# A change to a kernel

A Trainium2 kernel in raw Bass for eight cores. Each change is traced through the code before it is run; then its result is given, and at the end why.

## The inputs

From the reference program:

~~~python
D_MODEL = 1024
BATCH = 8
SEQ = 2048
DEPTH = 2
DEC_BATCH = 128
DEC_SEQ = 8
PAST_LEN = 16384
PAGE_SIZE = 128
MIX_WIDTH = D_MODEL
POOL_WIDTH = MIX_WIDTH // 2
CONV_WIDTH = MIX_WIDTH - POOL_WIDTH
POOL_WINDOWS = (2, 4, 8, 16)
N_POOL_GROUPS = len(POOL_WINDOWS)
POOL_GC = POOL_WIDTH // N_POOL_GROUPS
POOL_BUF = max(POOL_WINDOWS) - 1
CONV_K = 3
CONV_BUF = CONV_K - 1
N_CONV_HEADS = 8
D_FF = 4 * D_MODEL
PLE_DIM = 256
IN_COLS = POOL_WIDTH + 3 * CONV_WIDTH
EPS = 1e-6
kernel_name = "hybrid_pool_shortconv_decoder_step"
def setup_inputs(seed: int = 0) -> dict:
    key = jax.random.key(seed)
    ks = jax.random.split(key, 24)
    n = lambda k, s, sc=1.0: jax.random.normal(k, s, jnp.float32) * sc
    return {
        "x_prompt": n(ks[0], (BATCH, SEQ, D_MODEL)),
        "x_sample": n(ks[1], (DEC_BATCH, DEC_SEQ, D_MODEL)),
        "state_pool": n(ks[2], (DEPTH, DEC_BATCH, POOL_BUF, POOL_WIDTH)),
        "state_conv": n(ks[3], (DEPTH, DEC_BATCH, CONV_BUF, CONV_WIDTH)),
        "p_prompt": n(ks[4], (DEPTH, BATCH, SEQ, PLE_DIM)),
        "p_sample": n(ks[5], (DEPTH, DEC_BATCH, DEC_SEQ, PLE_DIM)),
        "norm_mix": 1.0 + n(ks[6], (DEPTH, D_MODEL), 0.05),
        "w_in": n(ks[7], (DEPTH, D_MODEL, IN_COLS), D_MODEL ** -0.5),
        "pool_w": n(ks[8], (DEPTH, N_POOL_GROUPS, POOL_GC, POOL_GC), POOL_GC ** -0.5),
        "pool_scale": 1.0 + n(ks[9], (DEPTH, POOL_WIDTH), 0.1),
        "conv_w": n(ks[10], (DEPTH, CONV_K, CONV_WIDTH), CONV_K ** -0.5),
        "conv_b": n(ks[11], (DEPTH, CONV_WIDTH), 0.02),
        "w_out": n(ks[12], (DEPTH, MIX_WIDTH, D_MODEL), MIX_WIDTH ** -0.5),
        "norm_mlp": 1.0 + n(ks[13], (DEPTH, D_MODEL), 0.05),
        "w_up": n(ks[14], (DEPTH, D_MODEL, D_FF), D_MODEL ** -0.5),
        "w_down": n(ks[15], (DEPTH, D_FF, D_MODEL), D_FF ** -0.5),
        "norm_ple": 1.0 + n(ks[16], (DEPTH, D_MODEL), 0.05),
        "w_ple_gate": n(ks[17], (DEPTH, D_MODEL, D_MODEL), D_MODEL ** -0.5),
        "w_ple_proj": n(ks[18], (DEPTH, PLE_DIM, D_MODEL), PLE_DIM ** -0.5),
        "norm_f": 1.0 + n(ks[19], (D_MODEL,), 0.05),
    }
~~~

## The kernel

This version passes the check below. Parts that the changes do not touch are left out, as marked.

~~~python
import numpy as np
from contextlib import ExitStack
import concourse.bass as bass
import concourse.mybir as mybir
from concourse.bass_utils import run_bass_kernel_spmd
F32 = mybir.dt.float32
BF16 = mybir.dt.bfloat16
AF = mybir.ActivationFunctionType
ALU = mybir.AluOpType
NCORES = 8
D = 1024
KT = 8
SEQ = 2048
NS = 128
NSEQ = 16
DSEQ = 8
DEPTH = 2
DFF = 4096
PLE = 256
EPS = 1e-6
POOL_BUF = 15
CONV_BUF = 2
HE = POOL_BUF + 1
ER = POOL_BUF + DSEQ
CR = CONV_BUF + DSEQ
TW = [512, 512, 512, 512, 128]
TOFF = [0, 512, 1024, 1536, 2048]
NTOK = SEQ + NS
NT = 5
SMP = 4
NSLOT = 9
V_NMIX, V_NMLP, V_NPLE, V_NF, V_PSC, V_CW, V_CB = 0, 16, 32, 48, 56, 64, 88
NVEC = 96
class Ch:
    def __init__(self, name):
        self.name = name
        self.count = 0
        self.sem = None
class Buf:
    __slots__ = ("w", "r", "arena")
    def __init__(self, arena=False):
        self.w = {}
        self.r = {}
        self.arena = arena
def _merge(dst, src):
    for c, v in src.items():
        if dst.get(c, 0) < v:
            dst[c] = v
class Prog:
    ENGS = ["pe", "act", "dve", "pool", "sp"]
    def __init__(self):
        self.engs = {n: Ch(n) for n in self.ENGS}
        self.progs = {n: [] for n in self.ENGS}
        self.waited = {n: {} for n in self.ENGS}
        self.chans = []
        self.barrier = {}
        self.arena_bufs = []
    def chan(self, name):
        c = Ch(name)
        self.chans.append(c)
        return c
    def abuf(self):
        b = Buf(arena=True)
        self.arena_bufs.append(b)
        return b
    def stage_barrier(self):
        for b in self.arena_bufs:
            _merge(self.barrier, b.w)
            _merge(self.barrier, b.r)
    def op(self, eng, fn, reads=(), writes=(), signal=True, chan=None):
        need = {}
        for b in reads:
            _merge(need, b.w)
        for b in writes:
            _merge(need, b.w)
            _merge(need, b.r)
            if b.arena:
                _merge(need, self.barrier)
        waits = []
        wd = self.waited[eng]
        pe_ch = self.engs["pe"]
        for c, v in need.items():
            if eng == "pe" and c is pe_ch:
                continue
            if wd.get(c, 0) < v:
                waits.append((c, v))
                wd[c] = v
        if chan is not None:
            chan.count += 16
            tok = {chan: chan.count}
            sig = (chan, 16)
        else:
            ch = self.engs[eng]
            tok = {ch: ch.count + 1}
            if signal:
                ch.count += 1
                sig = (ch, 1)
            else:
                sig = None
        self.progs[eng].append((waits, fn, sig))
        for b in reads:
            _merge(b.r, tok)
        for b in writes:
            b.w = dict(tok)
            b.r = {}
        return tok
class Agenda:
    def __init__(self):
        self.now = 0.0
        self.items = []
        self.n = 0
    def after(self, ahead, fn):
        self.n += 1
        self.items.append((self.now + ahead, self.n, fn))
    def advance(self, by):
        to = self.now + by
        while self.items:
            it = min(self.items, key=lambda z: (z[0], z[1]))
            if it[0] > to:
                break
            self.items.remove(it)
            self.now = it[0]
            it[2]()
        self.now = to
    def drain(self):
        while self.items:
            it = min(self.items, key=lambda z: (z[0], z[1]))
            self.items.remove(it)
            self.now = max(self.now, it[0])
            it[2]()
def build():
    nc = bass.Bass("TRN2", target_bir_lowering=False)
    dt_in = lambda name, shape: nc.dram_tensor(name, shape, F32, kind="ExternalInput").ap()
    dt_out = lambda name, shape: nc.dram_tensor(name, shape, F32, kind="ExternalOutput").ap()
# ... lines 135 to 153 left out
    P = Prog()
    A = Agenda()
    es = ExitStack()
    with es:
        sb = lambda name, shape, dt: es.enter_context(nc.sbuf_tensor(name, shape, dt))
        h = [sb(f"h{t}", [128, KT, TW[t]], F32) for t in range(NT)]
        xn = [sb(f"xn{t}", [128, KT, TW[t]], BF16) for t in range(NT)]
        fm_all = sb("fm", [128, KT * NTOK], BF16)
        fm = [fm_all[:, KT * TOFF[t]:KT * (TOFF[t] + TW[t])].rearrange("p (k n) -> p k n", k=KT) for t in range(NT)]
        ring = sb("ring", [128, NSLOT, KT * 256], BF16)
        pE = sb("pE", [128, 2176], F32)
# ... lines 165 to 167 left out
        EH = sb("EH", [128, 4, NSEQ * POOL_BUF], F32)
        CVH = sb("CVH", [128, DEPTH, 4, NSEQ * CONV_BUF], F32)
# ... lines 170 to 172 left out
        vec = sb("vec", [128, NVEC], F32)
        ones = sb("ones", [128, 128], BF16)
        invcnt = sb("invcnt", [128, 16], F32)
        pwb = sb("pwb", [128, 4, 128], BF16)
        sqs = sb("sqs", [128, KT, NS], BF16)
        arena = sb("arena", [128, 2600], F32)
        psum = [es.enter_context(nc.psum_tensor(f"ps{i}", [128, 512], F32)) for i in range(8)]
        af = lambda off, n: arena[:, off:off + n]
        E_T = [pE[:, i * 528:(i + 1) * 528] for i in range(4)]
        T_T = [af(0, 528), af(528, 528)]
        CV_T = [af(1056, 516), af(1572, 516)]
        Z_T = af(2088, 512)
        R_T = [af(0, 512), af(512, 512), af(1024, 512), af(1536, 512)]
        G_T = [af(0, 512), af(512, 512)]
        TMP_T = [af(1024, 512), af(1536, 512)]
        yt = [fm_all[:, i * 8192:(i + 1) * 8192].bitcast(F32).rearrange("p (k n) -> p k n", k=KT) for i in range(2)]
        hB = [[Buf() for _ in range(NT)] for _ in range(KT)]
        xnB = [[Buf() for _ in range(NT)] for _ in range(KT)]
        fmB = [[Buf() for _ in range(NT)] for _ in range(KT)]
        psB = [Buf() for _ in range(8)]
        slotB = [Buf() for _ in range(NSLOT)]
        lateB = [Buf() for _ in range(4)]
        by_col = [False] * NSLOT
        foldB = [Buf() for _ in range(4)]
        sqfB = [[Buf(), Buf()] for _ in range(3)]
        sqaB = [Buf() for _ in range(2)]
        sqf_free = [0, 1, 2]
        sq_bufs = [(sqf[:, i, :].bitcast(BF16)[:, j * 512:j * 512 + 512], sqfB[i][j:j + 1], i + 3 * j) for j in range(2) for i in range(3)]
        sq_bufs += [(fm[t][:, k, :], [fmB[k][t]], 6 + 2 * t + k) for t in (2, 3) for k in (2, 3)]
        sqsB = [Buf() for _ in range(KT)]
        EHB, vecB, onesB, invB, pwbB = [Buf() for _ in range(4)], Buf(), Buf(), Buf(), Buf()
        CVHB = [[Buf() for _ in range(4)] for _ in range(DEPTH)]
        carryEB = [Buf() for _ in range(4)]
        carryCVB = [Buf() for _ in range(4)]
        carrySB = [Buf() for _ in range(4)]
        EB = [P.abuf() for _ in range(4)]
        EhB = [P.abuf() for _ in range(4)]
        TB = [P.abuf() for _ in range(2)]
        CVB = [P.abuf() for _ in range(2)]
        CVhB = [P.abuf() for _ in range(2)]
        ZB = P.abuf()
        RB = [P.abuf() for _ in range(4)]
        GB = [P.abuf() for _ in range(2)]
        TMPB = [P.abuf() for _ in range(2)]
        pTB = P.abuf()
        ytB = [[Buf() for _ in range(KT)] for _ in range(2)]
        st = dict(bank=0, tmp=0, sq=0, sqa=0, norm=0, r=0, g=0, e=0, cv=0, x=0)
        reserved = set()
        def rot(key, n):
            i = st[key]
            st[key] = (i + 1) % n
            return i
        def next_bank():
            while True:
                b = rot("bank", 8)
                if b not in reserved:
                    return b
        ring_ch = [P.chan(f"ring{i}") for i in range(NSLOT)]
        late_ch = [P.chan(f"late{i}") for i in range(4)]
        x_ch = [P.chan(f"x{i}") for i in range(14)]
        misc_ch = [P.chan(f"mi{i}") for i in range(3)]
        eh_ch, pw_ch, p_ch = P.chan("eh"), P.chan("pw"), P.chan("p")
        st_ch = [P.chan(f"st{i}") for i in range(4)]
        y_ch = [P.chan(f"y{i}") for i in range(4)]
        def vcol(c):
            return vec[:, c:c + 1]
        wq = []
        for l in range(DEPTH):
            for half in range(2):
                wq += [w_in[l, part * 2 + half] for part in (0, 2, 3, 1)]
            wq += [w_out[l, i] for i in range(4)]
            for q in range(4):
                wq += [w_up[l, q * 4 + i] for i in range(4)] + [w_down[l, q * 4 + i] for i in range(4)]
            wq += [w_ple[l]] + [w_gate[l, i] for i in range(4)]
        ws = dict(issued=0, taken=0, free=[True] * NSLOT, slot={}, limit=4)
        w_in_at = {i for i, w in enumerate(wq) if w.shape[0] == 2}
        def first_blocks():
            for cc in range(2):
                for i in range(4):
                    o = slice(cc * KT * 128, (cc + 1) * KT * 128)
                    P.op("pool", lambda e, i=i, cc=cc, o=o: e.dma_start(out=ring[:, i, o], in_=wq[i][cc]),
                         reads=[hB[1][0]] if i + cc == 0 else [], writes=[lateB[i] if cc else slotB[i]], chan=(late_ch if cc else ring_ch)[i])
            for i in range(4):
                ws["slot"][i] = i
                ws["free"][i] = False
                by_col[i] = True
            ws["issued"] = 4
        def ws_pump():
            while ws["issued"] < min(ws["limit"], len(wq)) and any(ws["free"]):
                i = ws["issued"]
                s_ = ws["free"].index(True)
                ws["slot"][i] = s_
                by_col[s_] = i in w_in_at
                if by_col[s_]:
                    dst, src = ring[:, s_, :].rearrange("p (c n) -> p c n", c=2), wq[i].rearrange("c p n -> p c n")
                else:
                    dst, src = ring[:, s_, :], wq[i].rearrange("p a b -> p (a b)")
                P.op("pool", lambda e, dst=dst, src=src: e.dma_start(out=dst, in_=src),
                     writes=[slotB[s_]] + lateB[s_:s_ + 1], chan=ring_ch[s_])
                ws["free"][s_] = False
                ws["issued"] += 1
        def ws_more(limit):
            ws["limit"] = limit
            ws_pump()
        def ws_take():
            i = ws["taken"]
            ws["taken"] += 1
            assert i < ws["issued"], "weight block not yet issued"
            return ws["slot"][i]
        def ws_free(s_):
            ws["free"][s_] = True
            ws_pump()
        def wcol(s_, cc, k):
            o = (cc * KT + k) * 128 if by_col[s_] else k * 256 + cc * 128
            return ring[:, s_, o:o + 128]
        def mm(b, o, w, lhs, lB, rhs, rB, start, stop):
            P.op("pe", lambda e: e.matmul(psum[b][:, o:o + w], lhsT=lhs, rhs=rhs, start=start, stop=stop),
                 reads=lB + rB, writes=[psB[b]], signal=stop)
        held = set()
        xn_is = [None] * NT
        def sB(s_, cc):
            return [slotB[s_]] + (lateB[s_:s_ + 1] if cc else [])
        def proj(s_, cc, act, actB, t, want=None, also=(), part=None):
            assert want is None or xn_is[t] == want, "activations not yet normalized"
            lo, tw = part or (0, TW[t])
            b = next_bank()
            for k in range(KT):
                mm(b, 0, tw, wcol(s_, cc, k), sB(s_, cc) + list(also), act[t][:, k, lo:lo + tw], [actB[k][t]], k == 0, k == KT - 1)
            return b
        def step(t, n=KT, part=None):
            A.advance(n * ((part[1] if part else TW[t]) / 2400.0 + 0.0025))
        def load_x(t, parts=2, after=()):
            src = x_s if t == SMP else x_p[t]
            n = KT // parts
            for i in range(parts):
                ks = slice(i * n, i * n + n)
                P.op("sp", lambda e, src=src, t=t, ks=ks: e.dma_start(out=h[t][:, ks, :], in_=src[:, ks, :]),
                     reads=list(after), writes=[hB[k][t] for k in range(i * n, i * n + n)], chan=x_ch[rot("x", 14)])
        P.op("pool", lambda e: e.memset(ones[:], 1.0), writes=[onesB])
        P.op("act", lambda e: e.activation(out=sqs[:, 0, 0:1], in_=ones[:, 0:1], func=AF.Square), reads=[onesB], writes=[sqsB[0]])
        P.op("sp", lambda e: e.dma_start(out=vec[:], in_=vecs), writes=[vecB], chan=misc_ch[0])
        load_x(0, 4)
        for i in range(16):
            P.op("pool", lambda e, i=i: e.memset(invcnt[:, i:i + 1], 1.0 / (i + 1)), writes=[invB])
        first_blocks()
        load_x(SMP, 1, after=[slotB[3]])
        load_x(1, 4)
        P.op("sp", lambda e: e.dma_start(out=EH[:], in_=sp_in[0]), writes=EHB, chan=eh_ch)
        P.op("sp", lambda e: e.dma_start(out=CVH[:], in_=sc_in), writes=CVHB[0] + CVHB[1], chan=misc_ch[1])
        for t in range(2, 4):
            load_x(t)
        stage = fm_all[:, KT * TOFF[3] + 6 * 512:KT * TOFF[3] + 8 * 512].bitcast(F32)
        P.op("sp", lambda e: e.dma_start(out=stage, in_=pool_w[0].rearrange("p a b -> p (a b)")), writes=[fmB[6][3], fmB[7][3]], chan=pw_ch)
        class Norm:
            def __init__(self, t, gbase, dst, dstB, extra=(), gathered=False, part=None, head=None):
                self.t, self.gbase, self.dst, self.dstB, self.extra = t, gbase, dst, dstB, list(extra)
                self.lo, self.tw = part or (0, TW[t])
                self.head, self.waiting, self.rooted = head, [], False
                self.b = None
                self.done = 0
                self.gathered = gathered and t != SMP
            def square(self, k, eng="act"):
                t, lo, tw = self.t, self.lo, self.tw
                if t == SMP:
                    q = (sqs[:, k, :], [sqsB[k]], 20 + k)
                else:
                    q = self.buffer()
                assert q[2] not in held, "squares not yet summed"
                held.add(q[2])
                if eng == "act":
                    P.op("act", lambda e: e.activation(out=q[0][:, 0:tw], in_=h[t][:, k, lo:lo + tw], func=AF.Square),
                         reads=[hB[k][t]], writes=q[1])
                else:
                    P.op("dve", lambda e: e.tensor_tensor(out=q[0], in0=h[t][:, k, :], in1=h[t][:, k, :], op=ALU.mult),
                         reads=[hB[k][t]], writes=q[1])
                return q
            def buffer(self):
                if not self.gathered:
                    return sq_bufs[rot("sq", len(sq_bufs))]
                i = sqf_free.pop(0)
                return (sqf[:, i, :], sqfB[i], i)
            def gather(self, k, q):
                if k == 0:
                    self.acc = q
                    return None
                acc = self.acc
                o = acc
                if k == KT - 1:
                    i = rot("sqa", 2)
                    o = (sqa[:, i, :], [sqaB[i]], 30 + i)
                P.op("pool", lambda e: e.tensor_tensor(out=o[0], in0=acc[0], in1=q[0], op=ALU.add),
                     reads=acc[1] + q[1], writes=o[1])
                for z in [q] + ([acc] if k == KT - 1 else []):
                    held.discard(z[2])
                    sqf_free.append(z[2])
                return o
            def stat(self, q):
                tw = self.tw
                if self.b is None:
                    self.b = next_bank()
                    reserved.add(self.b)
                n = 1 if self.gathered else KT
                b, first, last = self.b, self.done == 0, self.done == n - 1
                held.discard(q[2])
                self.done += 1
                P.op("pe", lambda e: e.matmul(psum[b][:, 0:tw], lhsT=ones[:], rhs=q[0][:, 0:tw], start=first, stop=last),
                     reads=q[1] + [onesB], writes=[psB[b]])
                if last and self.head is None:
                    self.finish()
                return last
            def finish(self):
                self.ln()
                for n in self.waiting:
                    n.ln()
                self.exp()
                for n in self.waiting:
                    n.exp()
                self.rooted = True
            def ln(self):
                b, tw = self.b, self.tw
                P.op("act", lambda e: e.activation(out=psum[b][:, 0:tw], in_=psum[b][:, 0:tw], func=AF.Ln, scale=1.0 / D, bias=EPS),
                     reads=[psB[b]], writes=[psB[b]])
            def exp(self):
                b, tw = self.b, self.tw
                P.op("act", lambda e: e.activation(out=psum[b][:, 0:tw], in_=psum[b][:, 0:tw], func=AF.Exp, scale=-0.5),
                     reads=[psB[b]], writes=[psB[b]])
            def apply(self, k):
                t, lo, tw, b = self.t, self.lo, self.tw, self.b
                P.op("dve", lambda e: e.scalar_tensor_tensor(out=self.dst[:, k, lo:lo + tw], in0=h[t][:, k, lo:lo + tw], scalar=vcol(self.gbase + k),
                                                             in1=psum[b][:, 0:tw], op0=ALU.mult, op1=ALU.mult),
                     reads=[hB[k][t], psB[b], vecB], writes=[self.dstB[k]] + self.extra)
                if k == KT - 1:
                    A.after(9.0, lambda: reserved.discard(b))
                if k == KT - 1 and self.dst is xn[t]:
                    xn_is[t] = self.gbase
            def squares(self, lo=0, hi=KT):
                if lo == 0:
                    self.qs = []
                self.qs += [self.square(k) for k in range(lo, hi)]
            def sums(self, lo=0, hi=KT):
                for q in self.qs[lo:hi]:
                    self.stat(q)
            def applies(self):
                for k in range(KT):
                    self.apply(k)
            def whole(self, engs=("act", "dve"), fill=(0, 0, 0, 0)):
                for k in range(0, KT, 2):
                    qs = [self.square(k + i, engs[i]) for i in range(2)]
                    for q in qs:
                        self.stat(q)
                    warm(fill[k // 2])
                for k in range(KT):
                    self.apply(k)
            def follow(self, k, wait, lag, pace, then=None, gap=1.5, glag=8.7):
                def apply(i):
                    self.apply(i)
                    if i + 1 == KT and then is not None:
                        then()
                def square():
                    q = self.square(k)
                    if self.gathered:
                        A.after(0.3, lambda: add(q))
                    else:
                        A.after(lag, lambda: later(q))
                def add(q):
                    o = self.gather(k, q)
                    if k == KT - 1:
                        A.after(glag, lambda: later(o))
                def applies(gap):
                    for i in range(KT):
                        A.after(gap + i * pace, lambda i=i: apply(i))
                def later(q):
                    if self.stat(q):
                        if self.head is not None:
                            assert not self.head.rooted
                            self.head.waiting.append(self)
                            self.head_applies = applies
                            return
                        applies(gap)
                        for n in self.waiting:
                            n.head_applies(gap + KT * pace)
                A.after(wait, square)
        def to_xn(t, gbase, gathered=False):
            return Norm(t, gbase, xn[t], [xnB[k][t] for k in range(KT)], gathered=gathered)
        def warm(n):
            b = next_bank()
            for i in range(n):
                P.op("pe", lambda e: e.matmul(psum[b][:, 0:128], lhsT=ones[:], rhs=ones[:], start=True, stop=True),
                     reads=[onesB], writes=[psB[b]], signal=i == n - 1)
        def lead(slots, cc, t, order=None):
            banks = [next_bank() for _ in slots]
            for i, k in order or [(i, k) for k in range(KT) for i in range(len(slots))]:
                s_, b = slots[i], banks[i]
                mm(b, 0, TW[t], wcol(s_, cc, k), sB(s_, cc), xn[t][:, k, :], [xnB[k][t]], k == 0, k == KT - 1)
            return banks
        def arrival():
            order = []
            for k in range(KT):
                order += [(0, k), (1, k)]
                if k >= 2:
                    order += [(2, i) for i in (range(3) if k == 2 else [k])]
            return order + [(3, k) for k in range(KT)]
        def u_unit(l, s_, g, t, b=None):
            b_given = b
            smp = t == SMP
            tw = TW[t]
            i = rot("e", 4)
            E = E_T[i]
# ... lines 481 to 545 left out
        def conv_units(l, sc, sv, sbb, j, t, windows, b=None, b2=None, b3=None, defer=False):
# ... lines 547 to 550 left out
            CV = CV_T[i]
# ... lines 552 to 558 left out
            else:
                if t == 0:
                    P.op("pool", lambda e: e.memset(CV[:, 0:CONV_BUF], 0.0), writes=[CVhB[i]])
                else:
                    P.op("pool", lambda e: e.tensor_copy(out=CV[:, 0:CONV_BUF], in_=carryCV[:, j, :]), reads=[carryCVB[j]], writes=[CVhB[i]])
                n = CONV_BUF + tw
                tok = lambda T, o: T[:, o:o + tw]
                flat = lambda T: T
            if b is None:
                b = proj(sc, j % 2, xn, xnB, t, V_NMIX + l * 8)
            P.op("act", lambda e: e.activation(out=tok(CV, CONV_BUF), in_=flat(psum[b][:, 0:tw]), func=AF.Copy), reads=[psB[b]], writes=[CVB[i]])
            if b_given is None:
                step(t)
            if b2 is None:
                b2 = proj(sv, j % 2, xn, xnB, t, V_NMIX + l * 8)
            P.op("dve", lambda e: e.tensor_tensor(out=tok(CV, CONV_BUF), in0=tok(CV, CONV_BUF), in1=flat(psum[b2][:, 0:tw]), op=ALU.mult),
                 reads=[CVB[i], psB[b2]], writes=[CVB[i]])
            if smp:
                P.op("pool", lambda e: e.tensor_copy(out=hist, in_=cv3[:, :, DSEQ:CR]), reads=[CVB[i]], writes=[CVHB[l][j]])
            else:
                P.op("pool", lambda e: e.tensor_copy(out=carryCV[:, j, :], in_=CV[:, tw:tw + CONV_BUF]), reads=[CVB[i]], writes=[carryCVB[j]])
            m = n - CONV_BUF
            cw = V_CW + l * 12 + j
            def z_first():
                P.op("act", lambda e: e.activation(out=Z_T[:, 0:m], in_=CV[:, 2:n], func=AF.Identity, scale=vcol(cw + 8), bias=vcol(V_CB + l * 4 + j)),
                     reads=[CVB[i], CVhB[i], vecB], writes=[ZB])
            if not defer:
                z_first()
                windows()
            if b3 is None:
                step(t)
                b3 = proj(sbb, j % 2, xn, xnB, t)
                step(t)
            def z_rest():
                for o in (1, 0):
                    P.op("dve", lambda e, o=o: e.scalar_tensor_tensor(out=Z_T[:, 0:m], in0=CV[:, o:o + m], scalar=vcol(cw + 4 * o), in1=Z_T[:, 0:m],
                                                                      op0=ALU.mult, op1=ALU.add),
                         reads=[CVB[i], CVhB[i], vecB, ZB], writes=[ZB])
                P.op("dve", lambda e: e.tensor_tensor(out=flat(fm[t][:, 4 + j, :]), in0=tok(Z_T, 0), in1=flat(psum[b3][:, 0:tw]), op=ALU.mult),
                     reads=[ZB, psB[b3]], writes=[fmB[4 + j][t]])
            if defer:
                reserved.add(b3)
                return [z_first, windows, z_rest, lambda: reserved.discard(b3)]
            z_rest()
        def in_proj(l):
            for half in range(2):
                su, sc, sv, sb_ = [ws_take() for _ in range(4)]
                gs = [2 * half, 2 * half + 1]
                groups = [[0, SMP], [1], [2], [3]] if l == 0 else [[0], [1, SMP], [2], [3]]
                if l == 0 and half == 0:
                    groups = []
                    slots = (su, sc, sv, sb_)
                    warm(56)
                    to_xn(0, V_NMIX).whole(fill=(8, 8, 8, 30))
                    banks = lead(slots, 0, 0, arrival())
                    conv_units(l, sc, sv, sb_, 0, 0, u_unit(l, su, 0, 0, banks[0]), *banks[1:])
                    nm_s, nm = to_xn(SMP, V_NMIX), to_xn(1, V_NMIX)
                    def between(norm, win, squares):
                        if squares:
                            norm.sums()
                        norm.applies()
                        win()
                    u_unit(l, su, 1, 0)()
                    nm_s.squares()
                    conv_units(l, sc, sv, sb_, 1, 0, lambda: between(nm_s, lambda: None, True))
                    nm.squares(0, 4)
                    late = conv_units(l, sc, sv, sb_, 0, SMP, u_unit(l, su, 0, SMP), defer=True)
                    nm.squares(4, 8)
                    nm.sums(0, 4)
                    late += conv_units(l, sc, sv, sb_, 1, SMP, u_unit(l, su, 1, SMP), defer=True)
                    nm.sums(4, 8)
                    warm(24)
                    nm.applies()
                    for t in (1, 2, 3):
                        nm = to_xn(t + 1, V_NMIX) if t < 3 else None
                        if nm:
                            nm.squares()
                        banks = lead(slots, 0, t)
                        if t == 1:
# ... lines 638 to 642 left out
                        win = u_unit(l, su, 1, t)
                        if nm:
                            nm.sums()
                            conv_units(l, sc, sv, sb_, 1, t, lambda: between(nm, win, False))
                        else:
                            conv_units(l, sc, sv, sb_, 1, t, win)
# ... lines 649 to 652 left out
                    st["sq"] = 0
                for grp in groups:
                    if half == 1 and grp == [2]:
                        fold(l)
                    for g in gs:
# ... lines 658 to 669 left out
        def scale_pool_w_first():
            scale_pool_w(0, stage, [fmB[6][3], fmB[7][3]])
        def scale_pool_w(l, src, srcB):
            for g in range(4):
                P.op("dve", lambda e, g=g: e.tensor_scalar(out=pwb[:, g, :], in0=src[:, g * 128:(g + 1) * 128], scalar1=vcol(V_PSC + l * 4 + g), scalar2=0.5 if g == 0 else 1.0, op0=ALU.mult, op1=ALU.mult),
                     reads=srcB + [vecB], writes=[pwbB])
        def load_pool_w(l):
            P.op("sp", lambda e: e.dma_start(out=Z_T, in_=pool_w[l].rearrange("p a b -> p (a b)")), writes=[ZB], chan=pw_ch)
            scale_pool_w(l, Z_T, [ZB])
        def fold(l):
            so[:] = [ws_take() for _ in range(4)]
            def fold_mm(i):
                s_ = so[i]
                for gp in range(2):
                    b = next_bank()
                    for gg in range(2):
                        g = 2 * gp + gg
                        P.op("pe", lambda e, b=b, g=g, gg=gg: e.matmul(psum[b][:, gg * 256:gg * 256 + 256], lhsT=pwb[:, g, :], rhs=ring[:, s_, g * 256:g * 256 + 256], start=True, stop=True),
                             reads=[pwbB, slotB[s_]], writes=[psB[b]], signal=(gg == 1))
                    P.op("act", lambda e, b=b, gp=gp: e.activation(out=ring[:, s_, gp * 512:gp * 512 + 512], in_=psum[b][:], func=AF.Copy),
                         reads=[psB[b]], writes=[foldB[i]])
            for i in range(4):
                A.after(2.0 + 2.5 * i, lambda i=i: fold_mm(i))
        def res_unit(s_, cc, c, t, also=()):
            b = proj(s_, cc, fm, fmB, t, also=also)
            tw = TW[t]
            P.op("dve", lambda e: e.tensor_tensor(out=h[t][:, c, :], in0=h[t][:, c, :], in1=psum[b][:, 0:tw], op=ALU.add),
                 reads=[psB[b], hB[c][t]], writes=[hB[c][t]])
        def res_tiles(slots, gbase, folded, pace3=0.6):
            for grp in ([0, SMP], [1], [2], [3]):
                nms = [(t, to_xn(t, gbase, True)) for t in grp]
                for c in range(KT):
                    for t, nm in nms:
                        res_unit(slots[c // 2], c % 2, c, t, [foldB[c // 2]] if folded else [])
                        nm.follow(c, 0.0, 5.0, pace3 if t == 3 else 1.0)
                        step(t)
                    if grp == [3] and c % 2:
                        ws_free(slots[c // 2])
        def up_unit(l, s_, cc, c, t):
            b = proj(s_, cc, xn, xnB, t, V_NMLP + l * 8)
            tw = TW[t]
            i = rot("r", 4)
            P.op("act", lambda e: e.activation(out=R_T[i][:, 0:tw], in_=psum[b][:, 0:tw], func=AF.Relu), reads=[psB[b]], writes=[RB[i]])
            P.op("dve", lambda e: e.tensor_tensor(out=fm[t][:, c, :], in0=R_T[i][:, 0:tw], in1=R_T[i][:, 0:tw], op=ALU.mult),
                 reads=[RB[i]], writes=[fmB[c][t]])
            step(t)
        def gate_unit(l, s_, cc, sp_, c, t, part=None, on_pool=False):
            lo, tw = part or (0, TW[t])
            b1 = proj(s_, cc, xn, xnB, t, V_NPLE + l * 8, part=part)
            b2 = next_bank()
            for kk in range(2):
                mm(b2, 0, tw, ring[:, sp_, kk * D + c * 128:kk * D + c * 128 + 128], [slotB[sp_]],
                   pT[:, kk, TOFF[t] + lo:TOFF[t] + lo + tw], [pTB], kk == 0, kk == 1)
            i = rot("g", 2)
            P.op("act", lambda e: e.activation(out=G_T[i][:, 0:tw], in_=psum[b1][:, 0:tw], func=AF.Sigmoid), reads=[psB[b1]], writes=[GB[i]])
            if on_pool:
                j = rot("tmp", 2)
                tmp, tmpB, eng = TMP_T[j][:, 0:tw], TMPB[j], "pool"
            else:
                tmp, tmpB, eng = psum[b2][:, 0:tw], psB[b2], "dve"
            P.op("dve", lambda e: e.tensor_tensor(out=tmp, in0=G_T[i][:, 0:tw], in1=psum[b2][:, 0:tw], op=ALU.mult),
                 reads=[GB[i], psB[b2]], writes=[tmpB])
            P.op(eng, lambda e: e.tensor_tensor(out=h[t][:, c, lo:lo + tw], in0=h[t][:, c, lo:lo + tw], in1=tmp, op=ALU.add),
                 reads=[tmpB, hB[c][t]], writes=[hB[c][t]])
        def store_y(t):
            i = t % 2
            dst = y_s if t == SMP else y_p[t]
            tw = TW[t]
            for hf in range(2):
                ks = slice(hf * 4, hf * 4 + 4)
                P.op("sp", lambda e, ks=ks: e.dma_start(out=dst[:, ks, :], in_=yt[i][:, ks, 0:tw]),
                     reads=ytB[i][ks], chan=y_ch[2 * i + hf])
        def final_norm(t, head):
            return Norm(t, V_NF, yt[t % 2], ytB[t % 2], extra=[fmB[k][t2] for k in range(KT) for t2 in range(NT)] if t < 2 else (), gathered=t < 3)
        def gate_follow(nm, t, c, last):
            if not last:
                nm.follow(c, 3.0, 4.5, 0.9 if t == SMP else 2.4 if t == 3 else 2.0, gap=10.0 if t == 3 else 1.5)
            else:
                nm.follow(c, 3.0, 4.5, 0.9 if t in (3, SMP) else 2.0, lambda: store_y(t))
        for l in range(DEPTH):
            P.stage_barrier()
            in_proj(l)
            res_tiles(list(so), V_NMLP + l * 8, True)
            P.stage_barrier()
            P.op("pool", lambda e, l=l: e.dma_start(out=pT, in_=p_in[l]), writes=[pTB], chan=p_ch)
            for q in range(4):
                su = [ws_take() for _ in range(4)]
                if q == 0:
                    for wv in ([0, SMP, 1], [2], [3]):
                        for c in range(4):
                            for t in wv:
                                up_unit(l, su[c // 2], c % 2, c, t)
                    ws_free(su[0])
                    ws_free(su[1])
                    su = su[2:]
                for i, s_ in enumerate(su):
                    for cc in range(2):
                        for t in range(NT):
                            up_unit(l, s_, cc, 2 * i + cc + (4 if q == 0 else 0), t)
                    ws_free(s_)
                sd = [ws_take() for _ in range(4)]
                if q == 2 and l + 1 < DEPTH:
                    load_pool_w(l + 1)
                if q < 3:
                    for i, s_ in enumerate(sd):
                        for cc in range(2):
                            for t in range(NT):
                                res_unit(s_, cc, 2 * i + cc, t)
                                step(t)
                        ws_free(s_)
                else:
                    res_tiles(sd, V_NPLE + l * 8, False, 1.7)
            sp_ = ws_take()
            sg = [ws_take() for _ in range(4)]
            last = l == DEPTH - 1
            woven = [(0, c) for c in range(4)] + [u for c in range(4, KT) for u in ((SMP, 2 * c - 8), (SMP, 2 * c - 7), (0, c))]
            paired = [(0, c) for c in range(4)] + [u for c in range(4, KT) for u in ((SMP, 2 * c - 8), (SMP, 2 * c - 7), (0, c))]
            solo = lambda t: [(t, c) for c in range(KT)]
            for seq in [solo(t) for t in range(NT)] if last else [paired] + [solo(t) for t in (1, 2, 3)]:
                nms = {}
                for t in sorted(set(t for t, _ in seq)):
                    head = nms.get(0)
                    if last:
                        nms[t] = final_norm(t, head)
                    else:
                        nms[t] = Norm(t, V_NMIX + (l + 1) * 8, xn[t], [xnB[k][t] for k in range(KT)], gathered=True, head=head)
                for t, c in seq:
                    gate_unit(l, sg[c // 2], c % 2, sp_, c, t, None, t != SMP and c % 2 == 0)
                    gate_follow(nms[t], t, c, last)
                    step(t, 10)
                    if c % 2 and t == (SMP if last else 3):
                        ws_free(sg[c // 2])
            ws_free(sp_)
        A.drain()
        assert ws["taken"] == len(wq) and ws["issued"] == len(wq), (ws["taken"], ws["issued"], len(wq))
        final_waits = [(c, c.count) for c in st_ch + y_ch if c.count > 0]
        all_ch = list(P.engs.values()) + P.chans
        for c in all_ch:
            c.sem = es.enter_context(nc.semaphore(c.name))
        block = es.enter_context(nc.Block())
        def replay(name, e, tail=()):
            for waits, fn, sig in P.progs[name]:
                for c, v in waits:
                    e.wait_ge(c.sem, v)
                ins = fn(e)
                if sig is not None:
                    ins.then_inc(sig[0].sem, sig[1])
            for c, v in tail:
                e.wait_ge(c.sem, v)
        @block.tensor
        def _(e):
            replay("pe", e)
        @block.scalar
        def _(e):
            replay("act", e)
        @block.vector
        def _(e):
            replay("dve", e)
        @block.gpsimd
        def _(e):
            replay("pool", e)
        @block.sync
        def _(e):
            replay("sp", e, tail=final_waits)
    return nc
_NC = None
def kernel(x_prompt, x_sample, state_pool, state_conv, p_prompt, p_sample,
# ... lines 837 to 840 left out
    if _NC is None:
        _NC = build()
# ... lines 843 to 847 left out
    def blocks(w):
        w = f(w)
        l, kk, n = w.shape
        w = w.reshape(l, kk // 1024, KT, 128, n // 256, 256)
        return f(w.transpose(0, 1, 4, 3, 2, 5).reshape(l, kk // 1024 * (n // 256), 128, KT, 256))
# ... lines 853 to 870 left out
    R = res.results
# ... lines 872 to 881 left out
~~~

## The check

Each version is built for the chip and then run in the instruction-level simulator with its race detector on. The run must end, and the outputs must be finite and agree with the reference within bounds. A version can fail by a data race, a semaphore race, a deadlock, NaN or inf, wrong values, a read of memory that it has not written, or a refusal by the build. The simulator fills memory that was never written with NaN and refuses most reads of bytes that still belong to an earlier tile. The race detector takes semaphore waits and drains, with what follows from them, as order. Queue order serves between TensorE's matmuls and transposes, except in the row-tile case below; on another engine it does not order a compute instruction's write after an earlier compute instruction's read, whatever the distance. It also counts as data races, when nothing orders them, two engines on one PSUM bank and 32-partition quadrant, reads included; two matmuls from different row tiles of one tiling mode into one bank and quadrant; and two Pool instructions in which different Q7 cores both read or both write the same 16 partitions, the cores being counted from each operand's start partition. A wait on an engine's compute instruction covers its earlier compute instructions. Most reads of SBUF or PSUM bytes last written under another tensor's name are refused, padding included.

## Change 1, to the kernel above

~~~diff
--- before.py
+++ after.py
@@ -186,6 +186,7 @@
         G_T = [af(0, 512), af(512, 512)]
         TMP_T = [af(1024, 512), af(1536, 512)]
         yt = [fm_all[:, i * 8192:(i + 1) * 8192].bitcast(F32).rearrange("p (k n) -> p k n", k=KT) for i in range(2)]
+        yt.append(xn[0][:, 0:4, :].rearrange("p k n -> p (k n)").bitcast(F32).rearrange("p (k n) -> p k n", k=KT))
         hB = [[Buf() for _ in range(NT)] for _ in range(KT)]
         xnB = [[Buf() for _ in range(NT)] for _ in range(KT)]
         fmB = [[Buf() for _ in range(NT)] for _ in range(KT)]
@@ -215,7 +216,7 @@
         GB = [P.abuf() for _ in range(2)]
         TMPB = [P.abuf() for _ in range(2)]
         pTB = P.abuf()
-        ytB = [[Buf() for _ in range(KT)] for _ in range(2)]
+        ytB = [[Buf() for _ in range(KT)] for _ in range(3)]
         st = dict(bank=0, tmp=0, sq=0, sqa=0, norm=0, r=0, g=0, e=0, cv=0, x=0)
         reserved = set()
         def rot(key, n):
@@ -233,7 +234,7 @@
         misc_ch = [P.chan(f"mi{i}") for i in range(3)]
         eh_ch, pw_ch, p_ch = P.chan("eh"), P.chan("pw"), P.chan("p")
         st_ch = [P.chan(f"st{i}") for i in range(4)]
-        y_ch = [P.chan(f"y{i}") for i in range(4)]
+        y_ch = [P.chan(f"y{i}") for i in range(10)]
         def vcol(c):
             return vec[:, c:c + 1]
         wq = []
@@ -327,7 +328,7 @@
             def __init__(self, t, gbase, dst, dstB, extra=(), gathered=False, part=None, head=None):
                 self.t, self.gbase, self.dst, self.dstB, self.extra = t, gbase, dst, dstB, list(extra)
                 self.lo, self.tw = part or (0, TW[t])
-                self.head, self.waiting, self.rooted = head, [], False
+                self.head, self.waiting, self.rooted, self.ending = head, [], False, False
                 self.b = None
                 self.done = 0
                 self.gathered = gathered and t != SMP
@@ -394,9 +395,18 @@
                      reads=[psB[b]], writes=[psB[b]])
             def exp(self):
                 b, tw = self.b, self.tw
+                if self.ending:
+                    P.op("act", lambda e: e.activation(out=Z_T, in_=psum[b][:], func=AF.Exp, scale=-0.5), reads=[psB[b]], writes=[ZB])
+                    self.share()
                 P.op("act", lambda e: e.activation(out=psum[b][:, 0:tw], in_=psum[b][:, 0:tw], func=AF.Exp, scale=-0.5),
                      reads=[psB[b]], writes=[psB[b]])
+            def share(self):
+                for k in (4, 5, 6):
+                    P.op("pool", lambda e, k=k: e.tensor_tensor(out=self.dst[:, k, :], in0=h[3][:, k, :], in1=Z_T, op=ALU.mult),
+                         reads=[hB[k][3], ZB], writes=[self.dstB[k]])
             def apply(self, k):
+                if self.ending and k in (4, 5, 6):
+                    return
                 t, lo, tw, b = self.t, self.lo, self.tw, self.b
                 P.op("dve", lambda e: e.scalar_tensor_tensor(out=self.dst[:, k, lo:lo + tw], in0=h[t][:, k, lo:lo + tw], scalar=vcol(self.gbase + k),
                                                              in1=psum[b][:, 0:tw], op0=ALU.mult, op1=ALU.mult),
@@ -430,6 +440,9 @@
                         then()
                 def square():
                     q = self.square(k)
+                    if self.ending and k in (4, 5, 6):
+                        P.op("act", lambda e: e.activation(out=h[3][:, k, :], in_=h[3][:, k, :], func=AF.Identity, scale=vcol(self.gbase + k)),
+                             reads=[hB[k][3], vecB], writes=[hB[k][3]])
                     if self.gathered:
                         A.after(0.3, lambda: add(q))
                     else:
@@ -604,7 +617,7 @@
             for half in range(2):
                 su, sc, sv, sb_ = [ws_take() for _ in range(4)]
                 gs = [2 * half, 2 * half + 1]
-                groups = [[0, SMP], [1], [2], [3]] if l == 0 else [[0], [1, SMP], [2], [3]]
+                groups = [[0, SMP], [1], [2], [3]]
                 if l == 0 and half == 0:
                     groups = []
                     slots = (su, sc, sv, sb_)
@@ -732,20 +745,26 @@
             P.op(eng, lambda e: e.tensor_tensor(out=h[t][:, c, lo:lo + tw], in0=h[t][:, c, lo:lo + tw], in1=tmp, op=ALU.add),
                  reads=[tmpB, hB[c][t]], writes=[hB[c][t]])
         def store_y(t):
-            i = t % 2
+            i = 2 if t == SMP else t % 2
             dst = y_s if t == SMP else y_p[t]
-            tw = TW[t]
-            for hf in range(2):
-                ks = slice(hf * 4, hf * 4 + 4)
-                P.op("sp", lambda e, ks=ks: e.dma_start(out=dst[:, ks, :], in_=yt[i][:, ks, 0:tw]),
-                     reads=ytB[i][ks], chan=y_ch[2 * i + hf])
+            n = 2 if t == 3 else 4
+            for lo in range(0, KT, n):
+                ks = slice(lo, lo + n)
+                P.op("sp", lambda e, ks=ks: e.dma_start(out=dst[:, ks, :], in_=yt[i][:, ks, 0:TW[t]]),
+                     reads=ytB[i][ks], chan=y_ch[2 * t + lo // n])
         def final_norm(t, head):
-            return Norm(t, V_NF, yt[t % 2], ytB[t % 2], extra=[fmB[k][t2] for k in range(KT) for t2 in range(NT)] if t < 2 else (), gathered=t < 3)
+            i = 2 if t == SMP else t % 2
+            extra = [xnB[k][0] for k in range(KT)] if t == SMP else [fmB[k][t2] for k in range(KT) for t2 in range(NT)] if t < 2 else ()
+            nm = Norm(t, V_NF, yt[i], ytB[i], extra=extra, gathered=t < 3, head=head)
+            nm.ending = t == 3
+            return nm
         def gate_follow(nm, t, c, last):
             if not last:
-                nm.follow(c, 3.0, 4.5, 0.9 if t == SMP else 2.4 if t == 3 else 2.0, gap=10.0 if t == 3 else 1.5)
+                nm.follow(c, 3.0, 4.5, 0.9 if t == SMP else 2.0)
             else:
-                nm.follow(c, 3.0, 4.5, 0.9 if t in (3, SMP) else 2.0, lambda: store_y(t))
+                nm.follow(c, 3.0, 4.5, 0.5 if t == SMP else 1.0, lambda: store_y(t), glag=6.0)
+                if t == 3 and c == KT - 1:
+                    P.op("act", lambda e: e.activation(out=sqs[:, 0, 0:1], in_=ones[:, 0:1], func=AF.Ln), reads=[onesB], writes=[sqsB[0]])
         for l in range(DEPTH):
             P.stage_barrier()
             in_proj(l)
@@ -783,9 +802,9 @@
             sg = [ws_take() for _ in range(4)]
             last = l == DEPTH - 1
             woven = [(0, c) for c in range(4)] + [u for c in range(4, KT) for u in ((SMP, 2 * c - 8), (SMP, 2 * c - 7), (0, c))]
-            paired = [(0, c) for c in range(4)] + [u for c in range(4, KT) for u in ((SMP, 2 * c - 8), (SMP, 2 * c - 7), (0, c))]
+            paired = [(t, c) for c in range(KT) for t in (0, SMP)]
             solo = lambda t: [(t, c) for c in range(KT)]
-            for seq in [solo(t) for t in range(NT)] if last else [paired] + [solo(t) for t in (1, 2, 3)]:
+            for seq in ([woven] if last else [paired]) + [solo(t) for t in (1, 2, 3)]:
                 nms = {}
                 for t in sorted(set(t for t, _ in seq)):
                     head = nms.get(0)
@@ -794,10 +813,10 @@
                     else:
                         nms[t] = Norm(t, V_NMIX + (l + 1) * 8, xn[t], [xnB[k][t] for k in range(KT)], gathered=True, head=head)
                 for t, c in seq:
-                    gate_unit(l, sg[c // 2], c % 2, sp_, c, t, None, t != SMP and c % 2 == 0)
+                    gate_unit(l, sg[c // 2], c % 2, sp_, c, t, None, t != SMP and c % 2 == 0 and not (last and t == 3 and c == 6))
                     gate_follow(nms[t], t, c, last)
                     step(t, 10)
-                    if c % 2 and t == (SMP if last else 3):
+                    if c % 2 and t == 3:
                         ws_free(sg[c // 2])
             ws_free(sp_)
         A.drain()
~~~

### Trace

1. Hunks in order.
- `yt.append`: `yt[2]` is an F32 view of `xn[0][:, 0:4, :]`.
- `ytB` grows to 3 sets, `y_ch` to 10 channels.
- `Norm.ending` is a new flag.
- `exp`: when ending, an extra ACT Exp from PSUM into `Z_T`, then `share`, Pool multiplies into `yt[1]` for k 4, 5, 6. `apply` skips those k.
- `square`: when ending, ACT scales `h[3][:, k, :]` in place.
- `groups`: layer 1 takes SMP with tile 0.
- `store_y`, `final_norm`: new index, channels, `extra`, `head`.
- `gate_follow`: new timings and a dummy Ln into `sqs`.
- Gate order: `paired`, `woven`, `on_pool`, `ws_free`.

2. `yt[2]` shape: 4 × 512 bf16 = 4096 bytes = 1024 F32, so [128, 8, 128], matching `TW[SMP]` = 128. Does it overwrite `xn[0]` while PE reads it? SMP applies write `extra = xnB[k][0]` for all k, so they wait on earlier readers. The remaining danger is a tile-0 projection traced after the overwrite. SMP has `head = nms[0]`, so its applies are scheduled from the head's `later`, which follows square 7 of tile 0, which follows `gate_unit(0, 7)`, the last reader. The store reads the bytes under the name `xn0`, as written.

3. Head assertion in `woven`. Order: (0,0..3), (S,0), (S,1), (0,4), ... (S,6), (S,7), (0,7). A step of tile 0 is 10 × 0.2158 = 2.158, of SMP 0.558. With (S,7) at time T, its `later` runs at T + 3 + 4.5 = T + 7.5. (0,7) is at T + 0.558, and its `later` runs at T + 0.558 + 3 + 0.3 + 6.0 = T + 9.86. SMP joins `waiting` before `rooted` is set, so `assert not self.head.rooted` holds. `head_applies` keeps the closure with `store_y(SMP)`.

4. Head assertion in `paired` (layer 0). (0,7) at T, (S,7) at T + 2.158. SMP `later`: T + 9.66. Head `later`: T + 3 + 0.3 + 8.7 = T + 12.0. The assertion holds here too.

5. `assert want is None or xn_is[t] == want` for layer 1 with the new `groups`. Tile 0 applies end at T + 12 + 1.5 + 14 = T + 27.5. SMP applies start at T + 12 + 17.5 and end 6.3 later, T + 35.8. Three solo tiles add about 52, so both are normalized before `in_proj(1)`. Tile 3, with gap 1.5 instead of 10, is ready earlier than before. The group loop body is left out and is not judged.

6. Gathered square buffers, three in `sqf_free`. Squares come every 2.158 or more; each is freed 0.3 later, with one accumulator held, so at most two are out. Across tiles the accumulator is freed at square 7 + 0.3, before the next tile's square 0. `sqa` rotates two slots, one per tile, 17 apart against a `glag` of 6.0. No pop from an empty list.

7. Tile 3 in the last layer is not gathered and takes `sq_bufs`, which is built with six in `sqf` halves, four in `fm[2]`, `fm[3]` at k 2, 3. Do those four collide with `yt`? In bf16 elements `fm[2]` starts at 8192, so k 2, 3 cover 9216..10240; `fm[3]` k 2, 3 cover 13312..14336. Both lie in `yt[1]` (8192..16384), at k 1 and k 5 (1024 elements per k). The base had this overlap, with `yt[1]` holding tile 1 and later tile 3.

8. Is the square write into `fm[2]` ordered after `store_y(1)`, which reads `ytB[1]` only? Tile 1's store uses `y_ch[2]`, `y_ch[3]`. The ACT square writes `fmB[k][2]`, whose last writer is a DVE apply with `extra`; the DMA read is not recorded there. The question is whether the rotation reaches indices 6..9. `st["sq"] = 0` is set in layer 0, half 0, and all later norms are gathered or SMP until tile 3's final norm. If `sq_bufs` still holds all ten there, eight squares then take indices 0..7, so k 6, 7 land in indices 6, 7, `fm[2][:, 2]` and `fm[2][:, 3]`, that is `yt[1]` k 1.

9. Does ACT reach the store's semaphore by a chain? In the base, `y_ch[2]` is waited on first by tile 3's applies, which come after these squares, so no direct wait existed there either. A chain would then be needed. Tile 2's DVE applies write `ytB[0]` and wait on tile 0's store. In the base all stores share SP, but tile 0's store is issued before tile 1's, so this gives no order on `y_ch[2]`. Whether `st["sq"]` is altered or advanced again in the omitted lines 649 to 669 cannot be read, so the index reached in step 8 is not certain; the change leaves the count of ungathered squares as it was, so the slots are the base's. Only timing differs, and the trace order of store 1 before tile 3's squares 6, 7 is the same in both. This place yields no new access.

10. The ending path. ACT squares `h[3][k]` (read recorded), then scales it with reads and writes on `hB[k][3]`, so it waits on its own square's token. `square` runs 3.0 after the gate add, the last writer. The product h·g·rstd is the same as in `apply`. `exp`: `ln` writes `psB[b]`; Exp into `Z_T` reads it; the in-place Exp writes `psB[b]` and waits on that read. `Z_T` is 512 F32 at arena 2088..2600, clear of `G_T` and `TMP_T` (0..2048); `ZB` is an arena buffer and carries the barrier. Pool operands are all SBUF starting at partition 0.

11. `share` writes `ytB[1][k]` and waits on tile 1's store through `b.r`: `store_y(1)` is traced about 6 + 3.3 + 8.5 = 18 after (1,7), well before tile 3's `exp`. Does the Pool write to `yt[1]` k 4..6 meet a squares buffer? Only k 5 overlaps `fm[3]` k 2, 3, and all stat matmuls precede `ln`, which precedes the `Z_T` Exp that Pool waits on. `apply(7)` still runs, releases the bank and triggers `store_y(3)`.

12. Channels: tile 0 uses 0, 1; tile 1 uses 2, 3; tile 2 uses 4, 5; tile 3 with n = 2 uses 6..9; SMP uses 2·4 + lo//4 = 8, 9. So `y_ch[8]` and `y_ch[9]` each take two DMAs. SMP's store comes first, count 16; tile 3's takes the count to 32. Is there a wait at 16? That needs a later writer of `ytB[2]`, and none exists; `extra` is not read by the store. The only waits are `final_waits` at 32, the full total, which both DMAs must complete to reach. No ambiguous wait arises.

13. Is `xn[0]` written after the SMP store? No norm to `xn` follows in the last layer. Tile 2's applies into `yt[0]` wait on `y_ch[0..1]` at 16: store 0 is traced at about T + 18.4 + 0, tile 2's applies past T + 40. Tile 1's applies carry `fmB` extras and touch `yt[1]` only.

14. Dummy Ln: reads `ones` = 1.0, gives 0, writes `sqsB[0]` after its PE reader; finite, never summed again.

15. `ws_free` on t == 3: tile 3 is now last in both layers, so each `sg` slot is freed once after its last use. For `on_pool` false at c 6, `tmp` is PSUM on DVE, as for odd c. Banks: in the gate phase at most three reserved at once, and `next_bank` has five left.

16. Weighing. No assertion fails and no certain fault was found. The riskiest new access is the SMP output over `xn[0]`, closed by `extra = [xnB[k][0] ...]` with `head=head`. The shared channels 8, 9 rank next, closed by the wait at 32. A residual race risk stays with step 9 and the omitted loop. The forecast is a pass.

Verdict before the run: it passes the check (chance of passing: 70 in 100).

### Result

The version passed the check. It also gave the right result on a Trainium2 chip.

## Why change 1 passed

A near version failed with a data race:

~~~text
PsumBankConflict: PSUM bank conflict (core 0): DVE READ(ps2) and the earlier Activation READ(ps2) both use PSUM bank 2, partitions 0-31, and nothing orders them: the earlier instruction is Activation instruction #887 and engine DVE is only synchronized with Activation instructions through #886.
Prior Instruction I-12348 : ACT Activation out=[dt.float32@arena_set+2088:[[2600, 128], [1, 512]]] in=[dt.float32@ps2_set:[[512, 128], [1, 512]], 0, 1, 0] func=ActivationFunctionType.Copy  update:S[act]++1
[cut]
~~~

From that version to this one:

~~~diff
--- before.py
+++ after.py
@@ -396,15 +396,15 @@
             def exp(self):
                 b, tw = self.b, self.tw
+                if self.ending:
+                    P.op("act", lambda e: e.activation(out=Z_T, in_=psum[b][:], func=AF.Exp, scale=-0.5), reads=[psB[b]], writes=[ZB])
+                    self.share()
                 P.op("act", lambda e: e.activation(out=psum[b][:, 0:tw], in_=psum[b][:, 0:tw], func=AF.Exp, scale=-0.5),
                      reads=[psB[b]], writes=[psB[b]])
-                if self.ending:
-                    P.op("act", lambda e: e.activation(out=Z_T, in_=psum[b][:], func=AF.Copy), reads=[psB[b]], writes=[ZB])
-                    self.share()
             def share(self):
-                for k in (5, 6):
+                for k in (4, 5, 6):
                     P.op("pool", lambda e, k=k: e.tensor_tensor(out=self.dst[:, k, :], in0=h[3][:, k, :], in1=Z_T, op=ALU.mult),
                          reads=[hB[k][3], ZB], writes=[self.dstB[k]])
             def apply(self, k):
-                if self.ending and k in (5, 6):
+                if self.ending and k in (4, 5, 6):
                     return
                 t, lo, tw, b = self.t, self.lo, self.tw, self.b
@@ -441,5 +441,5 @@
                 def square():
                     q = self.square(k)
-                    if self.ending and k in (5, 6):
+                    if self.ending and k in (4, 5, 6):
                         P.op("act", lambda e: e.activation(out=h[3][:, k, :], in_=h[3][:, k, :], func=AF.Identity, scale=vcol(self.gbase + k)),
                              reads=[hB[k][3], vecB], writes=[hB[k][3]])
~~~

The place most open to failure is the ending norm's PSUM bank. ACT now reads it for `Z_T`, and the DVE `apply` reads it as `in1=psum[b][:, 0:tw]`. `Prog.op` makes a reader wait only on `b.w`, so two readers of `psB[b]` get no wait between them.

The order inside `exp` closes this. The Exp into `Z_T` is traced first. The in-place Exp with `writes=[psB[b]]` follows, waits on `b.r`, and becomes the token that `apply` waits on. Every ACT access to the bank therefore ends before DVE reads it.

The near version traced `func=AF.Copy` into `Z_T` after the in-place Exp. The message names that Copy: output `arena_set+2088`, input `ps2`, Activation #887, with DVE synchronized only through #886, likely the in-place Exp. The DVE read is likely `apply`, since its line is cut.

The rule comes from the check and the message, and the Trainium skill, "PSUM — Partial Sum Buffer", agrees. Two engines on one bank and quadrant collide, reads against reads included, and colliding readers mostly get wrong data. The near version on a chip: not run.

In the base, the in-place Exp was the last ACT access to the bank, which is what protected `apply` there. Widening `(5, 6)` to `(4, 5, 6)` does not bear on the message.

The trace in hindsight. Step 10 traced the deciding order, the in-place Exp waiting on the `Z_T` read, but never named the ACT-against-DVE bank conflict it prevents. Step 16 ranked the `xn[0]` overwrite first instead.

Step 11 holds: 6 + 3.3 + 8.5 is 17.8, and all of tile 2 lies between (1,7) and tile 3's first unit. Step 13 holds too: 9.86 + 1.5 + 7 × 1.0 = 18.36, and tile 2's applies start near T + 45.9.

Steps 5, 8 and 9 rested on left-out lines. The pass settles step 9's doubt for the detector: whichever slots tile 3's squares took, they raised no race.

To carry over. When a change adds a read of a PSUM bank by one engine while another engine also reads it, check whether the dependency tracker orders reader against reader. If it does not, one of the two engines needs a wait that covers the other's read, as here, where the new read stands before the write that the other engine waits on.
